# A change to a kernel

A Trainium2 kernel in raw Bass. Each change is traced through the code before it is run; then its result is given, and at the end why.

## The inputs

From the reference program:

~~~python
D_MODEL = 1024
BATCH = 1
SEQ = 1024
DEPTH = 1
CHUNK = 64
HEAD_DIM = 64
RMS_EPS = 1e-6
NEG_INF = -1e30
A_HEADS = 8
A_KV_HEADS = 2
A_GROUP = A_HEADS // A_KV_HEADS
A_WINDOW = 128
A_WIN_CHUNKS = A_WINDOW // CHUNK
A_WIDTH = A_HEADS * HEAD_DIM
B_HEADS = 4
B_VDIM = 2 * HEAD_DIM
B_WIDTH = B_HEADS * B_VDIM
B_QBLOCK = 128
MIX_WIDTH = A_WIDTH + B_WIDTH
A_Q_COLS = A_HEADS * HEAD_DIM
A_K_COLS = A_KV_HEADS * HEAD_DIM
A_V_COLS = A_KV_HEADS * HEAD_DIM
A_G_COLS = A_WIDTH
B_Q_COLS = B_HEADS * 2 * HEAD_DIM
B_K_COLS = B_HEADS * 2 * HEAD_DIM
B_V_COLS = B_WIDTH
B_G_COLS = B_WIDTH
IN_WIDTH = A_Q_COLS + A_K_COLS + A_V_COLS + A_G_COLS + B_Q_COLS + B_K_COLS + B_V_COLS + B_G_COLS
kernel_name = "hybrid_swa_sink_diffattn_alibi_sandwich"
_drawn_inputs = setup_inputs
def setup_inputs(seed: int = 0) -> dict:
    key = jax.random.key(seed)
    ks = jax.random.split(key, 12)
    f32 = jnp.float32
    return {
        "x": jax.random.normal(ks[0], (BATCH, SEQ, D_MODEL), f32),
        "w_in": jax.random.normal(ks[1], (DEPTH, D_MODEL, IN_WIDTH), f32) * D_MODEL ** -0.5,
        "w_out": jax.random.normal(ks[2], (DEPTH, MIX_WIDTH, D_MODEL), f32) * MIX_WIDTH ** -0.5,
        "pre_norm_g": 1.0 + 0.05 * jax.random.normal(ks[3], (DEPTH, D_MODEL), f32),
        "post_norm_g": 1.0 + 0.05 * jax.random.normal(ks[4], (DEPTH, D_MODEL), f32),
        "sinks": 0.5 * jax.random.normal(ks[5], (DEPTH, A_HEADS), f32),
        "lambda_q1": 0.1 * jax.random.normal(ks[6], (DEPTH, HEAD_DIM), f32),
        "lambda_k1": 0.1 * jax.random.normal(ks[7], (DEPTH, HEAD_DIM), f32),
        "lambda_q2": 0.1 * jax.random.normal(ks[8], (DEPTH, HEAD_DIM), f32),
        "lambda_k2": 0.1 * jax.random.normal(ks[9], (DEPTH, HEAD_DIM), f32),
        "subln_g": 1.0 + 0.05 * jax.random.normal(ks[10], (DEPTH, B_VDIM), f32),
    }
def setup_inputs(seed=0):
    import zlib
    import numpy as np
    out = dict(_drawn_inputs(seed))
    spreads = {}
    factors = {'sinks': 8.0, 'lambda_q1': 3.073, 'lambda_k2': 8.0}
    for name, (base, spread) in spreads.items():
        noise = np.random.default_rng([zlib.crc32(name.encode()), seed]).standard_normal(out[name].shape)
        drawn = base * np.exp(spread * noise) if base else spread * noise
        out[name] = __import__('jax').numpy.asarray(drawn.astype(out[name].dtype))
    for name, factor in factors.items():
        out[name] = (out[name] * factor).astype(out[name].dtype)
    return out
~~~

## The kernel

This version passes the check below. Parts that the changes do not touch are left out, as marked.

~~~python
import math
import concourse.bass as bass
from concourse import mybir
P = 128
SEQ, D_MODEL = 1024, 1024
CHUNK, HEAD_DIM = 64, 64
EPS = 1e-6
MASKED = -1e30
A_HEADS, A_KV = 8, 2
A_PAIRS = A_HEADS // A_KV
A_WIDTH = A_HEADS * HEAD_DIM
B_HEADS, B_WIDTH = 4, 512
TILES = SEQ // P
KT = D_MODEL // P
CHUNKS = SEQ // CHUNK
HALF = 512
LAMBDA_INIT = 0.8 - 0.6 * math.exp(-0.3 * 0)
SCALE = 1.0 / math.sqrt(HEAD_DIM)
AQ, AK = 0, A_WIDTH
AV = AK + A_KV * HEAD_DIM
AG = AV + A_KV * HEAD_DIM
BQ = AG + A_WIDTH
BK = BQ + B_WIDTH
BV = BK + B_WIDTH
BG = BV + B_WIDTH
V_WIDTH = B_WIDTH + A_KV * HEAD_DIM
VG = V_WIDTH // 2
UNITS = [("qB", 0), ("kB", 0), ("qB", 1), ("kA", 0), ("kB", 1), ("qB", 2), ("qA", 0), ("kB", 2),
         ("qA", 1), ("qA", 2), ("qA", 3), ("qB", 3), ("kB", 3), ("gB", 0), ("gB", 1), ("gB", 2),
         ("gA", 0), ("gA", 1), ("gA", 2), ("gA", 3), ("gB", 3)]
NU = len(UNITS)
GATES = [n for n, (kind, _) in enumerate(UNITS) if kind in ("gA", "gB")]
PLAIN = [n for n, (kind, _) in enumerate(UNITS) if kind in ("qA", "kA")]
STACKED = [n for n, (kind, _) in enumerate(UNITS) if kind in ("qB", "kB")]
B_ORDER = [0, 2, 1, 3]
PASSES = 3
PIECES = 6
KP = KT * PASSES // PIECES
RAW, SPLIT = 2, 3
XS = 3
WARM_UP = 24
WV_AT = 5
Y_PARTS = 3
WO_RAW = 4
OLDEST = NU % SPLIT
FIRST_PIECES = 24
B_UNITS = B_HEADS * TILES
PIECES_BESIDE = ([9, 4, 3, 4, 4, 5, 3, 7] + [5, 5, 2, 3, 6, 5, 2, 8] + [5, 5, 3, 4, 3, 5, 3, 6]
                 + [5, 3, 3, 1, 1, 4, 3, 4, 3, 2, 2, 4, 3, 2, 3, 2]
                 + [4, 7, 7, 6, 3, 6, 5, 5] + [6, 1, 5])
SCORES_FIRST = {1, 2, 3, 10, 11, 17, 18, 45}
PIECE_BETWEEN = {16, 27, 31, 44, 45}
A_BEFORE = 1
OUT_EVERY = 2
def slope_a(h):
    return 2.0 ** (-8.0 * (h + 1) / A_HEADS)
def slope_b(h):
    return 2.0 ** (-8.0 * (h + 1) / B_HEADS)
# ... lines 59 to 76 left out
    def store(n, half):
        steps.append(("store", n, half))
        if n not in PLAIN:
            later.append(("gate" if n in GATES else "store_low", n, half))
    def vector_parts():
        steps.extend(later)
        later.clear()
    order = [("b", u) for u in range(3 * TILES)] + [("a", c) for c in range(CHUNKS)]
    order += [("b", u) for u in range(3 * TILES, B_UNITS)]
    place = {unit: n for n, unit in enumerate(order)}
# ... lines 87 to 94 left out
        count = PIECES_BESIDE[slot]
        last = order[slot - 1] if 0 < slot <= len(order) else (None, None)
        if last[0] == "b":
            steps.append(("b_mix", last[1]))
        before = order[slot - 2] if 2 <= slot < len(order) + 2 else (None, 0)
# ... lines 100 to 105 left out
        first = [(f"{which}_transpose", unit, 0) if which == "b" else ("a_transpose", unit)
                 for which, unit in turning[:1]]
# ... lines 108 to 148 left out
    last = (NU - 1) * 2 * PIECES
# ... lines 150 to 163 left out
SCHEDULE = make_schedule()
def hybrid_layer(nc, x, w_in, w_out, pre_norm_g, post_norm_g, sinks, lambda_q1, lambda_k1,
                 lambda_q2, lambda_k2, subln_g, out):
    F32, F32R = mybir.dt.float32, mybir.dt.float32r
    ALU, ACT = mybir.AluOpType, mybir.ActivationFunctionType
    base = (nc.sbuf_base + 31) // 32 * 32
    KB = 1024
    def place(name, at_kb, shape, dtype=F32):
        return nc.alloc_sbuf_tensor_at(name, shape, dtype, offset=base + int(at_kb * KB))
    hT_hi = place("hT_hi", 0, [P, KT, SEQ], F32R)
    hT_lo = place("hT_lo", 32, [P, KT, SEQ], F32R)
# ... lines 175 to 192 left out
    dist_b = place("dist_b", 196.25, [P, SEQ])
    dist_a = place("dist_a", 200.25, [P, 2, P])
# ... lines 195 to 198 left out
    small = place("small", 206.25, [P, 352])
    wv_raw = place("wv_raw", 120, [P, KT, V_WIDTH])
    x_in = place("x_in", 140, [P, XS, D_MODEL])
    wv_hi = place("wv_hi", 152, [P, KT, V_WIDTH], F32R)
    wv_lo = place("wv_lo", 172, [P, KT, V_WIDTH], F32R)
    pre_g = place("pre_g", 201.75, [P, D_MODEL])
    lam_in = place("lam_in", 118, [P, 4, HEAD_DIM])
    wo_hi = place("wo_hi", 96, [P, KT, D_MODEL], F32R)
    wo_lo = place("wo_lo", 128, [P, KT, D_MODEL], F32R)
    wo_early = place("wo_early", 72, [P, 2 * SPLIT, D_MODEL])
    post_g = place("post_g", 201.75, [P, D_MODEL])
    x_res = place("x_res", 76, [P, 2, D_MODEL])
    y_out = place("y_out", 88, [P, 2, D_MODEL])
    taken = [0]
    def column(width):
        taken[0] += width
        assert taken[0] <= 352
        return small[:, taken[0] - width:taken[0]]
    x_square = column(TILES)
    x_mean = column(TILES)
    x_scale = column(TILES)
    min_b = column(2 * B_UNITS)
    sum_b = column(2 * B_UNITS)
    inv_b = column(2 * B_UNITS)
    mix_b = column(B_UNITS)
    square_b = column(4)
# ... lines 225 to 247 left out
    scores = nc.alloc_psum_tensor("scores", [P, 2048], F32)
    proj = nc.alloc_psum_tensor("proj", [P, 2, HALF], F32)
    banks = nc.alloc_psum_tensor("banks", [P, 1024], F32)
    turned = banks[:, 0:512]
    mixed = banks[:, 512:1024]
    def sem(name):
        return nc.alloc_semaphore(name)
    x_loaded = [sem(f"x_loaded{i}") for i in range(XS)]
    wv_loaded = [sem(f"wv_loaded{i}") for i in range(4)]
    w_loaded = [sem(f"w_loaded{i}") for i in range(RAW)]
    wo_loaded = [sem(f"wo_loaded{i}") for i in range(WO_RAW)]
    pre_g_loaded = sem("pre_g_loaded")
    post_g_loaded = sem("post_g_loaded")
    small_loaded = sem("small_loaded")
    v_shifted = sem("v_shifted")
    res_loaded = [sem("res_loaded0"), sem("res_loaded1")]
    stored = [sem("stored0"), sem("stored1")]
    ident_made = sem("ident_made")
    dist_made = sem("dist_made")
    pads_made = sem("pads_made")
    half_made = sem("half_made")
    consts_made = sem("consts_made")
    slopes_made = sem("slopes_made")
    dist_ready = sem("dist_ready")
    lam_exped = sem("lam_exped")
    x_squared = sem("x_squared")
    x_meaned = sem("x_meaned")
    x_scaled = sem("x_scaled")
    x_normed = sem("x_normed")
    x_turned = sem("x_turned")
    h_hi_ready = sem("h_hi_ready")
    h_lo_ready = sem("h_lo_ready")
    wv_hi_ready = sem("wv_hi_ready")
    wv_lo_first = sem("wv_lo_first")
    wv_lo_ready = sem("wv_lo_ready")
    v_projected = sem("v_projected")
    v_stored = sem("v_stored")
    w_hi_ready = sem("w_hi_ready")
    w_lo_ready = sem("w_lo_ready")
    projected = sem("projected")
# ... lines 288 to 324 left out
    y_added = sem("y_added")
    def x_turned_at(t):
        return scores[:, 1024 * (t % 2):1024 * (t % 2) + 1024].rearrange("p (k c) -> p k c", c=P)
    def by_chunk(tokens):
        return tokens.rearrange("p (c q) -> p c q", q=CHUNK)
    def a_half(j, half):
        return qT_A[:, j // 2, half * CHUNKS // 2:(half + 1) * CHUNKS // 2, j % 2, :]
    def a_scores_at(c, j):
        return 1024 * (c % 2) + 512 * (j // 2) + P * (j % 2)
    def y_parts(t, to):
        tokens = slice(P * t, P * t + P)
        a_parts = [(to[:, 2 * r:2 * r + 2, tokens].rearrange("p s (c q) -> p s c q", q=CHUNK),
                    qT_A[:, r, 2 * t:2 * t + 2].rearrange("p c s q -> p s c q")) for r in range(2)]
        return a_parts + [(to[:, A_PAIRS:KT, tokens], out_B[:, :, tokens])]
    def feature_parts(t):
        return [slice(0, KT // 2), slice(KT // 2, KT)] if t == 0 else [slice(0, KT)]
    def tile_count(t, part=None):
        return t + 2 if t or part is None else part + 1
    def halves_done(kind, index, half):
        return 2 * UNITS.index((kind, index)) + half + 1
    def plain_count(kind, index, half):
        return 2 * PLAIN.index(UNITS.index((kind, index))) + half + 1
    def stack_count(n, half):
        parts = [2 if UNITS[m][0] == "qB" else 4 for m in STACKED]
        at = STACKED.index(n)
        return 2 * sum(parts[:at]) + parts[at] * (half + 1)
    turned_users = [s for s in SCHEDULE
                    if s[0] in ("b_transpose", "b_finish_transpose", "a_transpose")]
    def turned_count(*step):
        return turned_users.index(step) + 1
    mixed_users = [s for s in SCHEDULE if s[0] == "a_values" or s[0] == "b_values" and s[1] % 4 == 3]
    def mixed_before(step):
        at = SCHEDULE.index(step)
        return sum(SCHEDULE.index(s) < at for s in mixed_users)
    def mixed_parts(u, r):
        parts = [1 + (v % TILES >= TILES // 2) for v in range(u + 1)]
        return sum(parts[:u]) + min(r + 1, parts[u])
    def gate_count(n, half):
        return 2 * GATES.index(n) + half + 1
    def proj_user(n, half):
        return 2 * TILES + 2 * n + half
    def wait_proj_free(engine, filling):
        before = filling - 2
        if before < 0:
            return
        if before < 2 * TILES:
            engine.wait_ge(v_stored, before + 1)
            return
        n, half = divmod(before - 2 * TILES, 2)
        if n in GATES:
            engine.wait_ge(gate_done, gate_count(n, half))
        elif n in STACKED:
            engine.wait_ge(stack_lo, stack_count(n, half))
        else:
            engine.wait_ge(plain_stored, plain_count(*UNITS[n], half))
    w_cols = w_in[0].rearrange("(k p) e -> p k e", p=P)
    def unit_columns(n):
        kind, i = UNITS[n]
        if kind == "kA":
            return [(AK, P)]
        if kind in ("qA", "gA"):
            first = (AQ if kind == "qA" else AG) + HEAD_DIM * i
            return [(first, HEAD_DIM), (first + A_PAIRS * HEAD_DIM, HEAD_DIM)]
        return [({"qB": BQ, "kB": BK, "gB": BG}[kind] + P * i, P)]
    def out_rows(k):
        if k < A_PAIRS:
            return [(HEAD_DIM * k, HEAD_DIM), (HEAD_DIM * (k + A_PAIRS), HEAD_DIM)]
        return [(A_WIDTH + P * B_ORDER[k - A_PAIRS], P)]
    def load_count(n):
        return sum(16 * len(unit_columns(m)) for m in range(n % RAW, n + 1, RAW))
    def wo_load_count(k):
        return sum(16 * len(out_rows(m)) for m in range(k % WO_RAW, k + 1, WO_RAW))
    def wo_raw(k):
        slot = k % WO_RAW
        if slot < 2:
            return wo_early[:, OLDEST + SPLIT * slot, :]
        return w_raw[:, slot - 2].rearrange("p k c -> p (k c)")
    v_runs = [[(BV, VG, 0)], [(BV + VG, B_WIDTH - VG, VG), (AV, P, B_WIDTH)]]
    with nc.Block() as block:
        @block.sync
        def _(sp):
            def load_x(t):
                if t >= XS:
                    sp.wait_ge(x_turned, tile_count(t - XS))
                sp.dma_start(x_in[:, t % XS, :], x[0, t * P:(t + 1) * P, :]).then_inc(x_loaded[t % XS], 16)
            load_x(0)
            sp.dma_start(pre_g[:, :], pre_norm_g[0:1, :].to_broadcast([P, D_MODEL])).then_inc(pre_g_loaded, 16)
            for part in range(2):
                k = slice(4 * part, 4 * part + 4)
                sp.dma_start(wv_raw[:, k, 0:VG], w_cols[:, k, BV:BV + VG]).then_inc(wv_loaded[part], 16)
            load_x(1)
            load_x(2)
            for i, (first, count, to) in enumerate(v_runs[1]):
                sp.dma_start(wv_raw[:, :, to:to + count],
                             w_cols[:, :, first:first + count]).then_inc(wv_loaded[2 + i], 16)
                load_x(3 + i)
            def load_small():
                sp.dma_start(sink_in, sinks[0:1, :].to_broadcast([P, A_HEADS])).then_inc(small_loaded, 16)
                sp.dma_start(sub_g, subln_g.rearrange("a e -> e a")).then_inc(small_loaded, 16)
                for v, vector in enumerate((lambda_q1, lambda_k1, lambda_q2, lambda_k2)):
                    sp.dma_start(lam_in[:, v, 0:HEAD_DIM],
                                 vector[0:1, :].to_broadcast([P, HEAD_DIM])).then_inc(small_loaded, 16)
            def load_w(n):
                if n >= RAW:
                    sp.wait_ge(w_hi_ready, n - RAW + 1)
                    sp.wait_ge(w_lo_ready, n - RAW + 1)
                to = 0
                for first, count in unit_columns(n):
                    sp.dma_start(w_raw[:, n % RAW, :, to:to + count],
                                 w_cols[:, :, first:first + count]).then_inc(w_loaded[n % RAW], 16)
                    to += count
            def load_wo(k):
                if k < 2:
                    sp.wait_ge(projected, 2 * (NU - SPLIT) + 2)
                elif k < WO_RAW:
                    sp.wait_ge(w_hi_ready, NU)
                    sp.wait_ge(w_lo_ready, NU)
                else:
                    sp.wait_ge(wo_hi_ready, k - WO_RAW + 1)
                    sp.wait_ge(wo_lo_ready[k % 2], (k - WO_RAW) // 2 + 1)
                to = 0
                for first, count in out_rows(k):
# ... lines 447 to 463 left out
            for k in range(KT):
                load_wo(k)
            sp.wait_ge(projected, 2 * NU)
            sp.wait_ge(gated, 2 * len(GATES))
            sp.dma_start(post_g[:, :],
                         post_norm_g[0:1, :].to_broadcast([P, D_MODEL])).then_inc(post_g_loaded, 16)
            for t in range(TILES):
                if t >= 2:
                    sp.wait_ge(y_added, 2 * t - 2)
                sp.dma_start(x_res[:, t % 2, :], x[0, t * P:(t + 1) * P, :]).then_inc(res_loaded[t % 2], 16)
            for t in range(2):
                sp.wait_ge(stored[t], 16 * 2 * (TILES // 2))
        @block.gpsimd
        def _(pool):
            def low_weights(n):
                pool.wait_ge(w_hi_ready, n + 1)
                nc.gpsimd.tensor_tensor(w_lo[:, n % SPLIT], w_raw[:, n % RAW],
                                        w_hi[:, n % SPLIT].bitcast(F32), ALU.subtract).then_inc(w_lo_ready, 1)
            def root(out_, in_, width, done):
                nc.gpsimd.tensor_tensor(out_, in_, neg_half[:, 0:width], ALU.pow).then_inc(done, 1)
            nc.gpsimd.memset(neg_half, -0.5).then_inc(half_made, 1)
            nc.gpsimd.memset(ident[:, :], 0.0).then_inc(ident_made, 1)
            pool.wait_ge(ident_made, 1)
            nc.gpsimd.affine_select(out=ident[:, :], in_=ident[:, :], compare_op=ALU.not_equal, fill=1.0,
                                    base=0, pattern=[[-1, P]], channel_multiplier=1).then_inc(ident_made, 1)
            pool.wait_ge(half_made, 1)
            for t in range(TILES):
                pool.wait_ge(x_squared, t + 1)
                nc.gpsimd.tensor_scalar(x_mean[:, t:t + 1], x_square[:, t:t + 1], 1.0, EPS, ALU.mult,
                                        ALU.add).then_inc(x_meaned, 1)
                pool.wait_ge(x_meaned, t + 1)
                root(x_scale[:, t:t + 1], x_mean[:, t:t + 1], 1, x_scaled)
                if t == 0:
                    pool.wait_ge(wv_hi_ready, 1)
                    k, cols = slice(0, 4), slice(0, VG)
                    nc.gpsimd.tensor_tensor(wv_lo[:, k, cols], wv_raw[:, k, cols], wv_hi[:, k, cols].bitcast(F32),
                                            ALU.subtract).then_inc(wv_lo_first, 1)
                if t == 2:
                    nc.gpsimd.iota(dist_b[:, :], [[-1, SEQ]], base=SEQ - P, channel_multiplier=1,
                                   allow_small_or_imprecise_dtypes=True).then_inc(dist_made, 1)
                    nc.gpsimd.iota(dist_a[:, 1, :], [[-1, P]], base=CHUNK, channel_multiplier=1,
                                   allow_small_or_imprecise_dtypes=True).then_inc(dist_made, 1)
                if t == TILES - 1:
                    for n in (0, 1):
                        low_weights(n)
            for step, *i in SCHEDULE:
                if step == "split" and i[0] >= 2:
                    low_weights(i[0])
                elif step == "split_out" and i[0] % 2 == 0:
                    k = i[0]
                    pool.wait_ge(wo_hi_ready, k + 1)
                    nc.gpsimd.tensor_tensor(wo_lo[:, k, :], wo_raw(k), wo_hi[:, k, :].bitcast(F32),
                                            ALU.subtract).then_inc(wo_lo_ready[0], 1)
                elif step == "b_square":
                    f = i[0]
                    pool.wait_ge(b_squared, 4 * f + 4)
                    nc.gpsimd.tensor_scalar(mean_b, square_b, 1.0 / P, EPS, ALU.mult,
                                            ALU.add).then_inc(b_meaned, 1)
                    pool.wait_ge(b_meaned, f + 1)
                    if f:
                        pool.wait_ge(b_scaled, f)
                    root(rms_b, mean_b, 4, b_rooted)
                elif step == "a_weights":
                    c = i[0]
                    pool.wait_ge(a_inverted, c + 1)
                    w = a_weights[:, c % 2]
                    r = inv_a[:, 4 * (c % 2):4 * (c % 2) + 4].unsqueeze(2).to_broadcast([P, A_PAIRS, P])
                    nc.gpsimd.tensor_tensor(w, w, r, ALU.mult).then_inc(a_weighted, 1)
                elif step == "post":
                    t = i[0]
                    pool.wait_ge(y_meaned, t + 1)
                    root(y_scale[:, t % 2:t % 2 + 1], y_mean[:, t % 2:t % 2 + 1], 1, y_rooted)
        @block.scalar
        def _(act):
            def high_wv(k, cols, ready):
                act.wait_ge(wv_loaded[ready], 16)
                nc.scalar.activation(wv_hi[:, k, cols], wv_raw[:, k, cols], ACT.Copy).then_inc(wv_hi_ready, 1)
            def high_h(t, part=0):
                k = feature_parts(t)[part]
                act.wait_ge(x_turned, tile_count(t, part))
                nc.scalar.activation(hT_hi[:, k, t * P:(t + 1) * P], x_turned_at(t)[:, k],
                                     ACT.Copy).then_inc(h_hi_ready, 1)
            def square_x(t):
                act.wait_ge(x_loaded[t % XS], 16 * (t // XS + 1))
                if t:
                    act.wait_ge(x_squared, t)
                nc.scalar.activation(banks[:, :], x_in[:, t % XS, :], ACT.Square, scale=D_MODEL ** -0.5,
                                     accum_out=x_square[:, t:t + 1]).then_inc(x_squared, 1)
            def store_v(t, g):
                n = TILES * g + t
                act.wait_ge(v_projected, n + 1)
                nc.scalar.activation(v_sb[:, t, VG * g:VG * (g + 1)], proj[:, n % 2, 0:VG],
                                     ACT.Copy).then_inc(v_stored, 1)
            def high_weights(n):
                act.wait_ge(w_loaded[n % RAW], load_count(n))
                if n >= SPLIT:
                    act.wait_ge(projected, 2 * (n - SPLIT) + 2)
                nc.scalar.activation(w_hi[:, n % SPLIT], w_raw[:, n % RAW], ACT.Copy).then_inc(w_hi_ready, 1)
            square_x(0)
            high_h(0, 0)
            high_wv(slice(0, 4), slice(0, VG), 0)
            high_h(0, 1)
            high_wv(slice(4, 8), slice(0, VG), 1)
            square_x(1)
            for t in range(TILES):
                if t + 2 < TILES:
                    square_x(t + 2)
                if t + 1 < TILES:
                    high_h(t + 1)
                store_v(t, 0)
                if t == WV_AT:
                    high_wv(slice(0, 8), slice(VG, B_WIDTH), 2)
                if t == WV_AT + 1:
                    high_wv(slice(0, 8), slice(B_WIDTH, V_WIDTH), 3)
            for t in range(TILES):
                store_v(t, 1)
                if t < 2:
                    high_weights(t)
                if t == 4:
                    act.wait_ge(consts_made, 2)
                    nc.scalar.activation(lam_exp, lam_dot, ACT.Exp).then_inc(lam_exped, 1)
            for step, *i in SCHEDULE:
                if step == "split" and i[0] >= 2:
                    high_weights(i[0])
                elif step == "split_out":
                    k = i[0]
                    act.wait_ge(wo_loaded[k % WO_RAW], wo_load_count(k))
                    act.wait_ge(turned_full, len(turned_users))
                    nc.scalar.activation(wo_hi[:, k, :], wo_raw(k), ACT.Copy).then_inc(wo_hi_ready, 1)
                elif step == "store":
# ... lines 594 to 680 left out
                elif step == "y_split":
# ... lines 682 to 684 left out
                    act.wait_ge(projected, 2 * NU - 1 + half)
                    act.wait_ge(gated, 2 * len(GATES) - 1 + half)
                    for to, part in y_parts(t, hT_hi):
                        nc.scalar.activation(to, part, ACT.Copy).then_inc(y_hi_ready, 1)
# ... lines 689 to 699 left out
                elif step == "post":
                    t = i[0]
                    for half in range(2):
                        act.wait_ge(y_added, 2 * t + half + 1)
                        cols = slice(HALF * half, HALF * half + HALF)
                        act.dma_start(out[0, P * t:P * t + P, cols],
                                      y_out[:, t % 2, cols]).then_inc(stored[t % 2], 16)
        @block.vector
        def _(dve):
            def norm_x(t):
                if t == 0:
                    dve.wait_ge(pre_g_loaded, 16)
                dve.wait_ge(x_scaled, t + 1)
                for k in feature_parts(t):
                    cols = slice(P * k.start, P * k.stop)
                    nc.vector.scalar_tensor_tensor(x_in[:, t % XS, cols], x_in[:, t % XS, cols],
                                                   x_scale[:, t:t + 1], pre_g[:, cols], ALU.mult,
                                                   ALU.mult).then_inc(x_normed, 1)
            def low_h(t):
                tokens = slice(P * t, P * t + P)
                for part, k in enumerate(feature_parts(t)):
                    dve.wait_ge(h_hi_ready, tile_count(t, part))
                    nc.vector.tensor_tensor(hT_lo[:, k, tokens], x_turned_at(t)[:, k],
                                            hT_hi[:, k, tokens].bitcast(F32), ALU.subtract).then_inc(h_lo_ready, 1)
            def low_wv(k, cols, part):
                dve.wait_ge(wv_hi_ready, part + 1)
                nc.vector.tensor_tensor(wv_lo[:, k, cols], wv_raw[:, k, cols], wv_hi[:, k, cols].bitcast(F32),
                                        ALU.subtract).then_inc(wv_lo_ready, 1)
            def constants():
                dve.wait_ge(small_loaded, 16 * 6)
                for d in range(2):
                    a, b = (lam_in[:, v, 0:HEAD_DIM] for v in (2 * d, 2 * d + 1))
                    nc.vector.tensor_tensor_reduce(out=junk[:, HEAD_DIM * d:HEAD_DIM * (d + 1)], in0=a, in1=b,
                                                   scale=1.0, scalar=0.0, op0=ALU.mult, op1=ALU.add,
                                                   accum_out=lam_dot[:, d:d + 1]).then_inc(consts_made, 1)
                for side, part in enumerate((slice(0, CHUNK), slice(CHUNK, P))):
                    nc.vector.tensor_scalar(neg_sink[part, :], sink_in[part, side::2], -1.0, None,
                                            ALU.mult).then_inc(consts_made, 1)
                nc.vector.tensor_scalar(out_g, sub_g, 0.5 * (1.0 - LAMBDA_INIT), None,
                                        ALU.mult).then_inc(consts_made, 1)
                for j in range(A_PAIRS):
                    for side, part in enumerate((slice(0, CHUNK), slice(CHUNK, P))):
                        nc.vector.memset(q_scale[part, j:j + 1],
                                         SCALE / slope_a(j + A_PAIRS * side)).then_inc(slopes_made, 1)
                        nc.vector.memset(neg_slope[part, j:j + 1], -slope_a(2 * j + side)).then_inc(slopes_made, 1)
                nc.vector.memset(v_shift[0:CHUNK, 0, :], 0.0).then_inc(pads_made, 1)
                dve.wait_ge(dist_made, 2)
                lower = dist_a[CHUNK:P, 1, :]
                nc.vector.tensor_scalar(lower, lower, float(CHUNK), None, ALU.subtract).then_inc(dist_ready, 1)
                dve.wait_ge(dist_ready, 1)
                for d in (dist_b[:, :], dist_a[:, 1, :]):
                    nc.vector.scalar_tensor_tensor(d, d, -1.0, d, ALU.mult, ALU.min).then_inc(dist_ready, 1)
                dve.wait_ge(dist_ready, 3)
                nc.vector.memset(dist_b[0:CHUNK, SEQ - CHUNK:SEQ], MASKED).then_inc(dist_ready, 1)
                nc.vector.tensor_copy(dist_a[:, 0, CHUNK:P], dist_a[:, 1, CHUNK:P]).then_inc(dist_ready, 1)
                nc.vector.memset(dist_a[:, 0, 0:CHUNK], MASKED).then_inc(dist_ready, 1)
            def make_lambda():
                dve.wait_ge(lam_exped, 1)
                nc.vector.tensor_tensor(lam_dif, lam_exp[:, 1:2], lam_exp[:, 0:1],
                                        ALU.subtract).then_inc(consts_made, 1)
                dve.wait_ge(consts_made, 6)
                nc.vector.tensor_scalar(neg_lam, lam_dif, LAMBDA_INIT, None, ALU.subtract).then_inc(consts_made, 1)
            norm_x(0)
            low_h(0)
            low_wv(slice(4, 8), slice(0, VG), 1)
            norm_x(1)
            for t in range(TILES):
                if t + 2 < TILES:
                    norm_x(t + 2)
                if t + 1 < TILES:
                    low_h(t + 1)
                if t == WV_AT:
                    low_wv(slice(0, 8), slice(VG, B_WIDTH), 2)
                if t == WV_AT + 1:
                    low_wv(slice(0, 8), slice(B_WIDTH, V_WIDTH), 3)
            constants()
            make_lambda()
            dve.wait_ge(v_projected, 2 * TILES)
            nc.vector.memset(kT_A[:, 0:CHUNK], 0.0).then_inc(pads_made, 1)
            dve.wait_ge(dist_ready, 6)
            for step, *i in SCHEDULE:
                if step == "store_low":
# ... lines 782 to 786 left out
                    for m in range(2):
                        own = slice(HEAD_DIM * m, HEAD_DIM * (m + 1))
                        other = slice(HEAD_DIM * (1 - m), HEAD_DIM * (2 - m))
                        if kind == "qB":
                            q = q_stack[head][m]
                            nc.vector.scalar_tensor_tensor(
                                q[other, tokens], source[own, :], SCALE / slope_b(head), q[own, tokens].bitcast(F32),
                                ALU.mult, ALU.subtract).then_inc(stack_lo, 1)
                        else:
                            for part in (own, other):
                                nc.vector.tensor_tensor(k_lo[part, m, tokens], source[own, :],
                                                        k_hi[own, m, tokens].bitcast(F32),
                                                        ALU.subtract).then_inc(stack_lo, 1)
                elif step == "gate":
                    n, half = i
# ... lines 802 to 903 left out
                elif step == "post":
# ... lines 905 to 910 left out
                    for half in range(2):
# ... lines 912 to 914 left out
                        if half:
                            nc.vector.scalar_tensor_tensor(
                                y_mean[:, t % 2:t % 2 + 1], y_square[:, s:s + 1], EPS, y_square[:, s + 1:s + 2],
                                ALU.add, ALU.add).then_inc(y_meaned, 1)
                        nc.vector.tensor_tensor(y_out[:, t % 2, cols], scores[:, at:at + HALF], post_g[:, cols],
                                                ALU.mult).then_inc(y_weighted, 1)
                    dve.wait_ge(y_weighted, 2 * t + 2)
                    dve.wait_ge(res_loaded[t % 2], 16 * (t // 2 + 1))
                    dve.wait_ge(y_rooted, t + 1)
                    for half in range(2):
                        cols = slice(HALF * half, HALF * half + HALF)
                        nc.vector.scalar_tensor_tensor(y_out[:, t % 2, cols], y_out[:, t % 2, cols],
                                                       y_scale[:, t % 2:t % 2 + 1], x_res[:, t % 2, cols],
                                                       ALU.mult, ALU.add).then_inc(y_added, 1)
        @block.tensor
        def _(pe):
            def turn_x(t):
                if t >= 2:
                    pe.wait_ge(h_lo_ready, tile_count(t - 2))
                for part, ks in enumerate(feature_parts(t)):
                    pe.wait_ge(x_normed, tile_count(t, part))
                    for k in range(ks.start, ks.stop):
                        at = 1024 * (t % 2) + P * k
                        last = nc.tensor.transpose(scores[:, at:at + P], x_in[:, t % XS, P * k:P * k + P],
                                                   ident[:, :])
                    last.then_inc(x_turned, 1)
            def project_v(t, g):
                n = TILES * g + t
                wait_proj_free(pe, n)
                pe.wait_ge(h_hi_ready, tile_count(t, 0))
                tokens, cols = slice(P * t, P * t + P), slice(VG * g, VG * (g + 1))
                for p, (h, w) in enumerate(((hT_hi, wv_hi), (hT_lo, wv_hi), (hT_hi, wv_lo))):
                    if p == 1:
                        pe.wait_ge(h_lo_ready, tile_count(t))
                    for k in range(KT):
                        if n == 0 and k % 4 == 0:
                            if p == 0 and k:
                                pe.wait_ge(h_hi_ready, tile_count(0))
                            if p < 2:
                                pe.wait_ge(wv_hi_ready, k // 4 + 1)
                            elif k == 0:
                                pe.wait_ge(wv_lo_first, 1)
                            else:
                                pe.wait_ge(wv_lo_ready, 1)
                        elif n == TILES and k == 0:
                            if p < 2:
                                pe.wait_ge(wv_hi_ready, 4)
                            else:
                                pe.wait_ge(wv_lo_ready, 3)
                        last = nc.tensor.matmul(proj[:, n % 2, 0:VG], h[:, k, tokens], w[:, k, cols],
                                                start=(p == 0 and k == 0), stop=(p == PASSES - 1 and k == KT - 1))
                last.then_inc(v_projected, 1)
            pe.wait_ge(ident_made, 2)
            for _ in range(WARM_UP):
                nc.tensor.transpose(proj[:, 1, 0:P], ident[:, :], ident[:, :])
            turn_x(0)
            for t in range(TILES):
                project_v(t, 0)
                if t == 0:
                    turn_x(1)
                if t + 2 < TILES:
                    turn_x(t + 2)
            for t in range(TILES):
                project_v(t, 1)
            for step, *i in SCHEDULE:
                if step == "project":
                    n, half, p = i
                    to = proj[:, proj_user(n, half) % 2, :]
                    slot = n % SPLIT
                    if p == 0:
# ... lines 985 to 994 left out
                    if p == PIECES - 1:
                        last.then_inc(projected, 1)
                elif step == "b_scores":
                    u = i[0]
# ... lines 999 to 1093 left out
INPUTS = ["x", "w_in", "w_out", "pre_norm_g", "post_norm_g", "sinks", "lambda_q1", "lambda_k1",
          "lambda_q2", "lambda_k2", "subln_g"]
def kernel(**inputs):
    import concourse.bacc as bacc
    import numpy as np
    from concourse.bass_utils import run_bass_kernel_spmd
    nc = bacc.Bacc("TRN2", target_bir_lowering=False, num_devices=1)
    arrays = {f"in_{name}": np.ascontiguousarray(inputs[name]) for name in INPUTS}
    args = [nc.dram_tensor(name, a.shape, mybir.dt.from_np(a.dtype), kind="ExternalInput").ap()
            for name, a in arrays.items()]
    out = nc.dram_tensor("out", (1, SEQ, D_MODEL), mybir.dt.float32, kind="ExternalOutput").ap()
    hybrid_layer(nc, *args, out)
    result = run_bass_kernel_spmd(nc, [arrays], core_ids=[0])
    return result.results[0]["out"]
~~~

## The check

Each version is built for the chip and then run in the instruction-level simulator with its race detector on. The run must end, and the outputs must be finite and agree with the reference within bounds. A version can fail by a data race, a semaphore race, a deadlock, NaN or inf, wrong values, a read of memory that it has not written, or a refusal by the build. The simulator fills memory that was never written with NaN and refuses most reads of bytes that still belong to an earlier tile.

## Change 1, to the kernel above

~~~diff
--- before.py
+++ after.py
@@ -202,6 +202,7 @@
     wv_hi = place("wv_hi", 152, [P, KT, V_WIDTH], F32R)
     wv_lo = place("wv_lo", 172, [P, KT, V_WIDTH], F32R)
     pre_g = place("pre_g", 201.75, [P, D_MODEL])
+    g_row = place("g_row", 192, [1, D_MODEL])
     lam_in = place("lam_in", 118, [P, 4, HEAD_DIM])
     wo_hi = place("wo_hi", 96, [P, KT, D_MODEL], F32R)
     wo_lo = place("wo_lo", 128, [P, KT, D_MODEL], F32R)
@@ -215,7 +216,6 @@
         assert taken[0] <= 352
         return small[:, taken[0] - width:taken[0]]
     x_square = column(TILES)
-    x_mean = column(TILES)
     x_scale = column(TILES)
     min_b = column(2 * B_UNITS)
     sum_b = column(2 * B_UNITS)
@@ -253,10 +253,11 @@
     def sem(name):
         return nc.alloc_semaphore(name)
     x_loaded = [sem(f"x_loaded{i}") for i in range(XS)]
-    wv_loaded = [sem(f"wv_loaded{i}") for i in range(4)]
+    wv_loaded = [sem(f"wv_loaded{i}") for i in range(6)]
     w_loaded = [sem(f"w_loaded{i}") for i in range(RAW)]
     wo_loaded = [sem(f"wo_loaded{i}") for i in range(WO_RAW)]
-    pre_g_loaded = sem("pre_g_loaded")
+    g_row_loaded = sem("g_row_loaded")
+    pre_g_spread = sem("pre_g_spread")
     post_g_loaded = sem("post_g_loaded")
     small_loaded = sem("small_loaded")
     v_shifted = sem("v_shifted")
@@ -271,14 +272,12 @@
     dist_ready = sem("dist_ready")
     lam_exped = sem("lam_exped")
     x_squared = sem("x_squared")
-    x_meaned = sem("x_meaned")
     x_scaled = sem("x_scaled")
     x_normed = sem("x_normed")
     x_turned = sem("x_turned")
     h_hi_ready = sem("h_hi_ready")
     h_lo_ready = sem("h_lo_ready")
     wv_hi_ready = sem("wv_hi_ready")
-    wv_lo_first = sem("wv_lo_first")
     wv_lo_ready = sem("wv_lo_ready")
     v_projected = sem("v_projected")
     v_stored = sem("v_stored")
@@ -337,9 +336,10 @@
                     qT_A[:, r, 2 * t:2 * t + 2].rearrange("p c s q -> p s c q")) for r in range(2)]
         return a_parts + [(to[:, A_PAIRS:KT, tokens], out_B[:, :, tokens])]
     def feature_parts(t):
-        return [slice(0, KT // 2), slice(KT // 2, KT)] if t == 0 else [slice(0, KT)]
+        return [slice(0, KT // 2), slice(KT // 2, KT)] if t < 2 else [slice(0, KT)]
     def tile_count(t, part=None):
-        return t + 2 if t or part is None else part + 1
+        before = sum(len(feature_parts(m)) for m in range(t))
+        return before + (len(feature_parts(t)) if part is None else part + 1)
     def halves_done(kind, index, half):
         return 2 * UNITS.index((kind, index)) + half + 1
     def plain_count(kind, index, half):
@@ -407,17 +407,18 @@
                 if t >= XS:
                     sp.wait_ge(x_turned, tile_count(t - XS))
                 sp.dma_start(x_in[:, t % XS, :], x[0, t * P:(t + 1) * P, :]).then_inc(x_loaded[t % XS], 16)
-            load_x(0)
-            sp.dma_start(pre_g[:, :], pre_norm_g[0:1, :].to_broadcast([P, D_MODEL])).then_inc(pre_g_loaded, 16)
-            for part in range(2):
-                k = slice(4 * part, 4 * part + 4)
-                sp.dma_start(wv_raw[:, k, 0:VG], w_cols[:, k, BV:BV + VG]).then_inc(wv_loaded[part], 16)
-            load_x(1)
-            load_x(2)
+            sp.dma_start(g_row[:, :], pre_norm_g[0:1, :]).then_inc(g_row_loaded, 16)
+            for t in range(3):
+                load_x(t)
+                if t == 2:
+                    break
+                for part in (2 * t, 2 * t + 1):
+                    k = slice(2 * part, 2 * part + 2)
+                    sp.dma_start(wv_raw[:, k, 0:VG], w_cols[:, k, BV:BV + VG]).then_inc(wv_loaded[part], 16)
             for i, (first, count, to) in enumerate(v_runs[1]):
+                load_x(3 + i)
                 sp.dma_start(wv_raw[:, :, to:to + count],
-                             w_cols[:, :, first:first + count]).then_inc(wv_loaded[2 + i], 16)
-                load_x(3 + i)
+                             w_cols[:, :, first:first + count]).then_inc(wv_loaded[4 + i], 16)
             def load_small():
                 sp.dma_start(sink_in, sinks[0:1, :].to_broadcast([P, A_HEADS])).then_inc(small_loaded, 16)
                 sp.dma_start(sub_g, subln_g.rearrange("a e -> e a")).then_inc(small_loaded, 16)
@@ -487,25 +488,15 @@
             nc.gpsimd.affine_select(out=ident[:, :], in_=ident[:, :], compare_op=ALU.not_equal, fill=1.0,
                                     base=0, pattern=[[-1, P]], channel_multiplier=1).then_inc(ident_made, 1)
             pool.wait_ge(half_made, 1)
-            for t in range(TILES):
-                pool.wait_ge(x_squared, t + 1)
-                nc.gpsimd.tensor_scalar(x_mean[:, t:t + 1], x_square[:, t:t + 1], 1.0, EPS, ALU.mult,
-                                        ALU.add).then_inc(x_meaned, 1)
-                pool.wait_ge(x_meaned, t + 1)
-                root(x_scale[:, t:t + 1], x_mean[:, t:t + 1], 1, x_scaled)
-                if t == 0:
-                    pool.wait_ge(wv_hi_ready, 1)
-                    k, cols = slice(0, 4), slice(0, VG)
-                    nc.gpsimd.tensor_tensor(wv_lo[:, k, cols], wv_raw[:, k, cols], wv_hi[:, k, cols].bitcast(F32),
-                                            ALU.subtract).then_inc(wv_lo_first, 1)
-                if t == 2:
-                    nc.gpsimd.iota(dist_b[:, :], [[-1, SEQ]], base=SEQ - P, channel_multiplier=1,
-                                   allow_small_or_imprecise_dtypes=True).then_inc(dist_made, 1)
-                    nc.gpsimd.iota(dist_a[:, 1, :], [[-1, P]], base=CHUNK, channel_multiplier=1,
-                                   allow_small_or_imprecise_dtypes=True).then_inc(dist_made, 1)
-                if t == TILES - 1:
-                    for n in (0, 1):
-                        low_weights(n)
+            pool.wait_ge(g_row_loaded, 16)
+            nc.gpsimd.partition_broadcast(pre_g[:, :], g_row[:, :]).then_inc(pre_g_spread, 1)
+            pool.wait_ge(x_normed, tile_count(TILES - 3))
+            nc.gpsimd.iota(dist_b[:, :], [[-1, SEQ]], base=SEQ - P, channel_multiplier=1,
+                           allow_small_or_imprecise_dtypes=True).then_inc(dist_made, 1)
+            nc.gpsimd.iota(dist_a[:, 1, :], [[-1, P]], base=CHUNK, channel_multiplier=1,
+                           allow_small_or_imprecise_dtypes=True).then_inc(dist_made, 1)
+            for n in (0, 1):
+                low_weights(n)
             for step, *i in SCHEDULE:
                 if step == "split" and i[0] >= 2:
                     low_weights(i[0])
@@ -560,21 +551,26 @@
                     act.wait_ge(projected, 2 * (n - SPLIT) + 2)
                 nc.scalar.activation(w_hi[:, n % SPLIT], w_raw[:, n % RAW], ACT.Copy).then_inc(w_hi_ready, 1)
             square_x(0)
+            high_wv(slice(0, 2), slice(0, VG), 0)
+            high_wv(slice(2, 4), slice(0, VG), 1)
             high_h(0, 0)
-            high_wv(slice(0, 4), slice(0, VG), 0)
             high_h(0, 1)
-            high_wv(slice(4, 8), slice(0, VG), 1)
             square_x(1)
+            high_wv(slice(4, 6), slice(0, VG), 2)
+            high_wv(slice(6, 8), slice(0, VG), 3)
+            high_h(1, 0)
+            high_h(1, 1)
+            square_x(2)
             for t in range(TILES):
+                store_v(t, 0)
+                if t + 3 < TILES:
+                    square_x(t + 3)
                 if t + 2 < TILES:
-                    square_x(t + 2)
-                if t + 1 < TILES:
-                    high_h(t + 1)
-                store_v(t, 0)
+                    high_h(t + 2)
                 if t == WV_AT:
-                    high_wv(slice(0, 8), slice(VG, B_WIDTH), 2)
+                    high_wv(slice(0, 8), slice(VG, B_WIDTH), 4)
                 if t == WV_AT + 1:
-                    high_wv(slice(0, 8), slice(B_WIDTH, V_WIDTH), 3)
+                    high_wv(slice(0, 8), slice(B_WIDTH, V_WIDTH), 5)
             for t in range(TILES):
                 store_v(t, 1)
                 if t < 2:
@@ -707,20 +703,23 @@
         @block.vector
         def _(dve):
             def norm_x(t):
+                dve.wait_ge(x_squared, t + 1)
+                nc.vector.tensor_scalar(x_scale[:, t:t + 1], x_square[:, t:t + 1], EPS, 1.0, ALU.add,
+                                        ALU.mult).then_inc(x_scaled, 1)
                 if t == 0:
-                    dve.wait_ge(pre_g_loaded, 16)
+                    dve.wait_ge(pre_g_spread, 1)
                 dve.wait_ge(x_scaled, t + 1)
                 for k in feature_parts(t):
                     cols = slice(P * k.start, P * k.stop)
                     nc.vector.scalar_tensor_tensor(x_in[:, t % XS, cols], x_in[:, t % XS, cols],
                                                    x_scale[:, t:t + 1], pre_g[:, cols], ALU.mult,
                                                    ALU.mult).then_inc(x_normed, 1)
-            def low_h(t):
+            def low_h(t, part=0):
                 tokens = slice(P * t, P * t + P)
-                for part, k in enumerate(feature_parts(t)):
-                    dve.wait_ge(h_hi_ready, tile_count(t, part))
-                    nc.vector.tensor_tensor(hT_lo[:, k, tokens], x_turned_at(t)[:, k],
-                                            hT_hi[:, k, tokens].bitcast(F32), ALU.subtract).then_inc(h_lo_ready, 1)
+                k = feature_parts(t)[part]
+                dve.wait_ge(h_hi_ready, tile_count(t, part))
+                nc.vector.tensor_tensor(hT_lo[:, k, tokens], x_turned_at(t)[:, k],
+                                        hT_hi[:, k, tokens].bitcast(F32), ALU.subtract).then_inc(h_lo_ready, 1)
             def low_wv(k, cols, part):
                 dve.wait_ge(wv_hi_ready, part + 1)
                 nc.vector.tensor_tensor(wv_lo[:, k, cols], wv_raw[:, k, cols], wv_hi[:, k, cols].bitcast(F32),
@@ -760,18 +759,21 @@
                 dve.wait_ge(consts_made, 6)
                 nc.vector.tensor_scalar(neg_lam, lam_dif, LAMBDA_INIT, None, ALU.subtract).then_inc(consts_made, 1)
             norm_x(0)
-            low_h(0)
-            low_wv(slice(4, 8), slice(0, VG), 1)
+            low_wv(slice(0, 2), slice(0, VG), 0)
+            low_h(0, 0)
+            low_h(0, 1)
+            low_wv(slice(2, 4), slice(0, VG), 1)
             norm_x(1)
-            for t in range(TILES):
-                if t + 2 < TILES:
-                    norm_x(t + 2)
-                if t + 1 < TILES:
-                    low_h(t + 1)
-                if t == WV_AT:
-                    low_wv(slice(0, 8), slice(VG, B_WIDTH), 2)
+            low_wv(slice(4, 6), slice(0, VG), 2)
+            low_h(1, 0)
+            low_h(1, 1)
+            low_wv(slice(6, 8), slice(0, VG), 3)
+            for t in range(2, TILES):
+                norm_x(t)
+                low_h(t)
                 if t == WV_AT + 1:
-                    low_wv(slice(0, 8), slice(B_WIDTH, V_WIDTH), 3)
+                    low_wv(slice(0, 8), slice(VG, B_WIDTH), 4)
+            low_wv(slice(0, 8), slice(B_WIDTH, V_WIDTH), 5)
             constants()
             make_lambda()
             dve.wait_ge(v_projected, 2 * TILES)
@@ -938,44 +940,65 @@
                         last = nc.tensor.transpose(scores[:, at:at + P], x_in[:, t % XS, P * k:P * k + P],
                                                    ident[:, :])
                     last.then_inc(x_turned, 1)
-            def project_v(t, g):
+            V_PASSES = ((hT_hi, wv_hi), (hT_lo, wv_hi), (hT_hi, wv_lo))
+            def project_v(t, g, p, ks, first=False, last=False):
                 n = TILES * g + t
-                wait_proj_free(pe, n)
-                pe.wait_ge(h_hi_ready, tile_count(t, 0))
+                h, w = V_PASSES[p]
                 tokens, cols = slice(P * t, P * t + P), slice(VG * g, VG * (g + 1))
-                for p, (h, w) in enumerate(((hT_hi, wv_hi), (hT_lo, wv_hi), (hT_hi, wv_lo))):
-                    if p == 1:
-                        pe.wait_ge(h_lo_ready, tile_count(t))
-                    for k in range(KT):
-                        if n == 0 and k % 4 == 0:
-                            if p == 0 and k:
-                                pe.wait_ge(h_hi_ready, tile_count(0))
-                            if p < 2:
-                                pe.wait_ge(wv_hi_ready, k // 4 + 1)
-                            elif k == 0:
-                                pe.wait_ge(wv_lo_first, 1)
-                            else:
-                                pe.wait_ge(wv_lo_ready, 1)
-                        elif n == TILES and k == 0:
-                            if p < 2:
-                                pe.wait_ge(wv_hi_ready, 4)
-                            else:
-                                pe.wait_ge(wv_lo_ready, 3)
-                        last = nc.tensor.matmul(proj[:, n % 2, 0:VG], h[:, k, tokens], w[:, k, cols],
-                                                start=(p == 0 and k == 0), stop=(p == PASSES - 1 and k == KT - 1))
-                last.then_inc(v_projected, 1)
+                for k in ks:
+                    done = nc.tensor.matmul(proj[:, n % 2, 0:VG], h[:, k, tokens], w[:, k, cols],
+                                            start=(first and k == ks[0]), stop=(last and k == ks[-1]))
+                if last:
+                    done.then_inc(v_projected, 1)
             pe.wait_ge(ident_made, 2)
             for _ in range(WARM_UP):
                 nc.tensor.transpose(proj[:, 1, 0:P], ident[:, :], ident[:, :])
             turn_x(0)
+            ALL, EARLY, LATE = range(KT), range(KT // 2), range(KT // 2, KT)
+            pe.wait_ge(h_hi_ready, tile_count(0, 0))
+            pe.wait_ge(wv_hi_ready, 2)
+            project_v(0, 0, 0, EARLY, first=True)
+            for part in range(2):
+                pe.wait_ge(wv_lo_ready, part + 1)
+                if part:
+                    project_v(0, 0, 2, range(2, 4))
+                else:
+                    project_v(0, 0, 2, range(0, 2))
+                    pe.wait_ge(h_lo_ready, tile_count(0, 0))
+                    project_v(0, 0, 1, EARLY)
+            pe.wait_ge(h_hi_ready, tile_count(0))
+            for part in (2, 3):
+                pe.wait_ge(wv_hi_ready, part + 1)
+                project_v(0, 0, 0, range(2 * part, 2 * part + 2))
+            pe.wait_ge(h_lo_ready, tile_count(0))
+            project_v(0, 0, 1, LATE)
+            turn_x(1)
+            for part in range(2):
+                pe.wait_ge(h_hi_ready, tile_count(1, part))
+                project_v(1, 0, 0, LATE if part else EARLY, first=(part == 0))
+            for part in (2, 3):
+                pe.wait_ge(wv_lo_ready, part + 1)
+                project_v(0, 0, 2, range(2 * part, 2 * part + 2), last=(part == 3))
+            for t in range(1, TILES):
+                if t >= 2:
+                    wait_proj_free(pe, t)
+                    pe.wait_ge(h_hi_ready, tile_count(t))
+                    project_v(t, 0, 0, ALL, first=True)
+                    if t + 1 < TILES:
+                        turn_x(t + 1)
+                pe.wait_ge(h_lo_ready, tile_count(t))
+                project_v(t, 0, 1, ALL)
+                if t == 1:
+                    turn_x(2)
+                project_v(t, 0, 2, ALL, last=True)
+            pe.wait_ge(wv_hi_ready, 6)
             for t in range(TILES):
-                project_v(t, 0)
+                wait_proj_free(pe, TILES + t)
+                project_v(t, 1, 0, ALL, first=True)
+                project_v(t, 1, 1, ALL)
                 if t == 0:
-                    turn_x(1)
-                if t + 2 < TILES:
-                    turn_x(t + 2)
-            for t in range(TILES):
-                project_v(t, 1)
+                    pe.wait_ge(wv_lo_ready, 6)
+                project_v(t, 1, 2, ALL, last=True)
             for step, *i in SCHEDULE:
                 if step == "project":
                     n, half, p = i
~~~

### Trace

1. The hunks, in order.
 - `g_row` is added, [1, 1024] F32 at 192 KB. `x_mean` is dropped.
 - `wv_loaded` grows to 6. `g_row_loaded` and `pre_g_spread` replace `pre_g_loaded`. `x_meaned` and `wv_lo_first` go.
 - `feature_parts` gives two parts for t < 2, and `tile_count` sums the parts.
 - The SP queue loads `g_row`, x tiles 0 to 2 and four quarter loads of `wv_raw`, then alternates `load_x(3 + i)` with the wide loads.
 - Pool loses the per-tile root, the first low-part subtraction and its `x_squared` waits. It gains `partition_broadcast`, and the iotas wait on `x_normed`.
 - ScalarE: `high_wv` has six parts, and the order of `square_x`, `high_h` and `store_v` changes.
 - VectorE computes `x_scale` in `norm_x`. `low_h` takes a part, `low_wv` has six parts, and the order is new.
 - TensorE: `project_v` is one pass over chosen k, interleaved with `turn_x`.

2. Does `g_row` overlap a live buffer? `wv_lo` is 8*640*4 = 20480 bytes from 172 KB, so it ends at 192 KB. `g_row` ends at 196 KB, and `dist_b` starts at 196.25 KB. Lines 175 to 192 are left out, so another owner of 192 to 196 KB cannot be excluded by the layout. By order, `load_x(3)` waits `x_turned` >= 2. That needs `norm_x(0)`, which waits `pre_g_spread`, so later SP writes come after the broadcast. The SP writes before it go to `x_in` (140 to 152) and `wv_raw` (120 to 140).

3. Who writes `pre_g` before its first read? The DMA fills `g_row`, pool waits `g_row_loaded` 16, the broadcast increments `pre_g_spread`, and `norm_x(0)` waits for 1. Both operands are in SBUF, which GpSimd may access. The Trainium skill does not say more about this instruction. `post_g` reuses the bytes only after `projected` and `gated`.

4. Counts of the new parts. `tile_count(t)` is 2, 4, 5, 6, 7, 8, 9, 10 for t = 0 to 7. `x_normed`, `x_turned`, `h_hi_ready` and `h_lo_ready` each get 2, 2, then 1 per tile, so each reaches 10 only with tile 7. The counts agree.

5. Weight loads. Quarters 0 to 3 fill k pairs of columns 0:320 on `wv_loaded[0..3]`. The runs at 320:512 and 512:640 use indices 4 and 5. `high_wv` reads under the same indices. The SP waits at `load_x(3)` (2) and `load_x(4)` (4) need only tiles 0 and 1, whose quarters are already queued.

6. PSUM at the start. Tile 0 accumulates in `proj` bank 0 and tile 1 in bank 1, so the interleaved groups have separate `start` flags. The Trainium skill's PSUM page limits the clearing of written bits to one bank, so tile 1's `start` leaves tile 0's partial sum alone. Could ScalarE and VectorE meet in a `scores` bank? `high_h(0, 1)` reads k 4 to 7, the tile's second 2 KiB bank, while `low_h(0, 0)` reads the first after `h_hi_ready` 1. They are separate. `turn_x(2)` waits `h_lo_ready` 2, which closes reuse of tile 0's banks.

7. First trips. TensorE multiplies tile 0 by EARLY after `h_hi_ready` 1 and `wv_hi_ready` 2. `wv_lo_ready` 1 comes from VectorE's `low_wv` part 0, `h_lo_ready` 1 from `low_h(0, 0)`. `wv_lo_ready` 2 follows `low_h(0, 1)`, which waits `h_hi_ready` 2, and ScalarE reaches that without TensorE's products. `turn_x(1)` needs `x_normed` 4, from `norm_x(1)` after `square_x(1)`. `low_wv` parts 2 and 3 then bring `wv_lo_ready` 4 and `v_projected` 1. This stretch moves.

8. A middle trip. TensorE at t = 3 waits `v_stored` 2 and `h_hi_ready` 6, then `turn_x(4)` waits `x_normed` 7. VectorE reaches `norm_x(4)` after `low_h(3)`, with `x_squared` 5 from ScalarE's trip t = 1. That `square_x(4)` precedes `high_h(3)`, so nothing circles.

9. The late trips, where `low_wv` part 4 sits. VectorE at t = 6 runs `norm_x(6)`, `low_h(6)`, then, since `WV_AT + 1` is 6, `low_wv(slice(0, 8), slice(VG, B_WIDTH), 4)`. It waits `dve.wait_ge(wv_hi_ready, part + 1)`, value 5. Who gives the fifth increment? The four quarters give 4. The fifth is ScalarE's `high_wv(..., 4)` at `t == WV_AT`, trip 5.
 In that trip ScalarE first does `store_v(5, 0)`, skips `square_x(8)`, and runs `high_h(7)`, since 5 + 2 < 8. `high_h(7)` waits `x_turned` >= 10.

10. Can `x_turned` reach 10 before then? Only `turn_x(7)` gives the tenth, in TensorE's trip t = 6 after its pass 0. It waits `x_normed` >= `tile_count(7, 0)` = 10. The tenth increment of `x_normed` is in `norm_x(7)`, VectorE's trip t = 7, placed after the `low_wv` of trip 6. The circle is complete: VectorE waits for `wv_hi_ready` 5; ScalarE cannot issue it before `high_h(7)`; that waits for TensorE's `turn_x(7)`; that waits for VectorE's `norm_x(7)`. All four queue in program order, so no timing avoids it.

11. Do the engines get that far? TensorE at t = 6 waits `v_stored` 5 and `h_hi_ready` 9. ScalarE supplies the latter in trip 4, and `low_h(6)` passes on it. ScalarE's `store_v(5, 0)` needs `v_projected` 6, from TensorE's trip 5. So the stop falls at tile 7.

12. `x_scale`. The removed `root` raised mean + EPS to -0.5. The new line, `x_square[:, t:t + 1], EPS, 1.0, ALU.add, ALU.mult`, yields only mean + EPS. For a row mean square of 1.04 it gives 1.04 where about 0.98 is due. Values would be finite and several percent off per token. That is a real second fault, visible only if the run ended.

13. Remaining places. The iotas wait `x_normed` 8, reached by `norm_x(5)`, before the stop. `low_weights(0)` waits `w_hi_ready` 1, given after `store_v(0, 1)`, which TensorE's `wv_lo_ready` 6 would precede. The second column group waits for `wv_hi_ready` 6. Nothing there breaks the circle.

14. Weighing. The circle over `wv_hi_ready` 5, `x_turned` 10 and `x_normed` 10 is certain on every schedule and comes before any output. The missing inverse root would give wrong values but is never compared. No race was found on the way. The forecast is a hang in the projection of the value columns, with VectorE in `low_wv` part 4.

Verdict before the run: it deadlocks (chance of passing: 2 in 100).

### Result

The version deadlocked.

~~~text
DeadlockException: Deadlock detected!
simulate(): machine quiescent with 75 timeline(s) still parked — deadlock:
  core 0 I-125: parked on SemWait { wait: SyncWait { sync_type: semaphore, id: 126, ant_name: Some("pads_made"), wait_mode: sem_ge_imm, wait_value: Some(1), wait_reg: None }, receive_overhead_ns: 0 }
  core 0 I-1482: parked on SemWait { wait: SyncWait { sync_type: semaphore, id: 138, ant_name: Some("wv_hi_ready"), wait_mode: sem_ge_imm, wait_value: Some(5), wait_reg: None }, receive_overhead_ns: 7 }
  core 0 I-253: parked on SemWait { wait: SyncWait { sync_type: semaphore, id: 142, ant_name: Some("w_hi_ready"), wait_mode: sem_ge_imm, wait_value: Some(1), wait_reg: None }, receive_overhead_ns: 35 }
[cut]
~~~

## Trying a fix

Step 10 found the hang: I-1482, parked on `wv_hi_ready` >= 5, fits VectorE's `low_wv` part 4, placed before `norm_x(7)`. I-253, on `w_hi_ready` >= 1, fits Pool's `low_weights(0)`; I-125 on `pads_made` likely follows. The list is cut. Step 12's missing root also needs its power of -0.5.

~~~diff
--- before.py
+++ after.py
@@ -705,6 +705,6 @@
             def norm_x(t):
                 dve.wait_ge(x_squared, t + 1)
-                nc.vector.tensor_scalar(x_scale[:, t:t + 1], x_square[:, t:t + 1], EPS, 1.0, ALU.add,
-                                        ALU.mult).then_inc(x_scaled, 1)
+                nc.vector.tensor_scalar(x_scale[:, t:t + 1], x_square[:, t:t + 1], EPS, -0.5, ALU.add,
+                                        ALU.pow).then_inc(x_scaled, 1)
                 if t == 0:
                     dve.wait_ge(pre_g_spread, 1)
@@ -772,6 +772,5 @@
                 norm_x(t)
                 low_h(t)
-                if t == WV_AT + 1:
-                    low_wv(slice(0, 8), slice(VG, B_WIDTH), 4)
+            low_wv(slice(0, 8), slice(VG, B_WIDTH), 4)
             low_wv(slice(0, 8), slice(B_WIDTH, V_WIDTH), 5)
             constants()
~~~

`norm_x(7)` and `low_h(7)` now precede `low_wv` part 4, so `x_turned` reaches 10, `high_h(7)` passes and `wv_hi_ready` reaches 5. The order of `wv_lo_ready` increments stays the same, ending at 6. `ALU.pow` with -0.5 restores the inverse root on VectorE; its acceptance there is the new risk. Left-out SP waits may still hold old counts for the value weights, which could show as a race. Success is the likelier outcome. Chance of passing: 84 in 100.

The patched version was refused by the build.

~~~text
DOES NOT COMPILE: (TensorScalarPtr: I-1425)Source Kernel "kernel:"File "kernel.py",line 707 [INTERNAL_ERROR] [NCC_IXCG864] ISA check failed
 6# 0x000055F1FEF4359B in bin/walrus_driver
[cut]
~~~

### A second try, on top of the first

The build stops before simulation, so the run says nothing against the moved `low_wv` or the deadlock's cause; the patch for the second fault fell short. The printed refusal names `TensorScalarPtr` I-1425 at line 707 with NCC_IXCG864, ISA check failed, and is then cut. Line 707 falls at the start of `norm_x`, where the first try changed `tensor_scalar` to `ALU.add, ALU.pow`. The form with `ALU.mult` had been built, so the power on VectorE is likely what is refused. A repair can supply the exponent -0.5 on an engine that takes it. Pool's `root` does so with `tensor_tensor` and `neg_half`, in printed lines of the passing kernel. VectorE therefore keeps the mean plus EPS, signals `x_meaned`, and Pool raises `x_scale` in place before `x_scaled`.

~~~diff
--- before.py
+++ after.py
@@ -273,4 +273,5 @@
     lam_exped = sem("lam_exped")
     x_squared = sem("x_squared")
+    x_meaned = sem("x_meaned")
     x_scaled = sem("x_scaled")
     x_normed = sem("x_normed")
@@ -491,4 +492,7 @@
             pool.wait_ge(g_row_loaded, 16)
             nc.gpsimd.partition_broadcast(pre_g[:, :], g_row[:, :]).then_inc(pre_g_spread, 1)
+            for t in range(TILES):
+                pool.wait_ge(x_meaned, t + 1)
+                root(x_scale[:, t:t + 1], x_scale[:, t:t + 1], 1, x_scaled)
             pool.wait_ge(x_normed, tile_count(TILES - 3))
             nc.gpsimd.iota(dist_b[:, :], [[-1, SEQ]], base=SEQ - P, channel_multiplier=1,
@@ -705,6 +709,6 @@
             def norm_x(t):
                 dve.wait_ge(x_squared, t + 1)
-                nc.vector.tensor_scalar(x_scale[:, t:t + 1], x_square[:, t:t + 1], EPS, -0.5, ALU.add,
-                                        ALU.pow).then_inc(x_scaled, 1)
+                nc.vector.tensor_scalar(x_scale[:, t:t + 1], x_square[:, t:t + 1], EPS, 1.0, ALU.add,
+                                        ALU.mult).then_inc(x_meaned, 1)
                 if t == 0:
                     dve.wait_ge(pre_g_spread, 1)
~~~

Each tile gets one `x_meaned` and one `x_scaled`, so both reach 8, and both writes to `x_scale` are ordered. Pool finishes `partition_broadcast` first and waits on nothing later than `norm_x`, so no new circle forms; the iotas still precede `constants`. The instruction forms were all built before. What remains is one more semaphore, and left-out waits that may hold stale counts for the value weights, which only a completed run can show. A pass is likely. Chance of passing: 86 in 100.

The patched version passed the check.

The run confirms that the moved `low_wv` and the power on Pool together pass the check; neither hunk was tested alone in a passing run, and the patched version was not run on a chip. The patch cures both faults. It gives up the scale made wholly on VectorE: each `norm_x` again waits for Pool. Pool's iotas now stand behind the root of tile 7, so their wait on `x_normed` 8 is redundant.

## Why change 1 failed

The first rule comes from the code: each engine's block runs its waits in program order, so a wait must not stand before the work that its own increment depends on. Before the change, ScalarE's `high_wv` in trip `WV_AT` stood behind `high_h(6)` and needed neither `norm_x(7)` nor `turn_x(7)`. VectorE, which ran `norm_x(t + 2)` first, had already issued `norm_x(6)` and `norm_x(7)` before its `low_wv`. The change made ScalarE's look-ahead longer, so that `high_h(7)` precedes `high_wv`, and took VectorE's away, so that `norm_x(7)` follows `low_wv`; the two together close the circle.

The second fault has its own rule. A step moved to another engine must keep its whole arithmetic, and the build must accept that arithmetic on the new engine. Before the change, Pool's `root` with `neg_half` supplied the power. The refusal after the first try fits a power that VectorE's `tensor_scalar` does not take.

A chip would hang as well, since the circle lies in the engines' own waits (not run).

The trace in hindsight. The forecast before change 1 was right, and by the right cause: steps 9 and 10 decided it. In step 10, "All four queue in program order" fits the four operations it lists; they stand on three engines, VectorE, ScalarE and TensorE. The recounts 2, 4, 5 to 10 for `tile_count`, and 8 for the iotas, hold.

The second fault, step 12, is real in the code: `x_scale` lacked the -0.5 power. The patched version does not have it, since Pool calls `root` on `x_scale` in place; the wrong values alone were not run. The first try's forecast named the acceptance of `ALU.pow` as its new risk, and the build stopped there. Step 2's doubt about a hidden owner of 192 to 196 KB rested on left-out lines, as did the tries' doubt about stale counts in SP waits; the pass with `g_row` unchanged shows no fault from either in the simulator.

To carry over. When a software pipeline's look-ahead is changed on any engine, shortened or lengthened, recheck each wait left inside the loop: follow its increment back through the other engines, and see whether it needs a later trip of the same loop. When arithmetic moves to another engine, check that every operation moves with it and that the new engine takes it.
